# A change to a kernel

A Trainium2 kernel in raw Bass. Each change is traced through the code before it is run; then its result is given, and at the end why.

## The inputs

From the reference program:

~~~python
D_MODEL = 1024
BATCH = 1
SEQ = 256
DEPTH = 1
DEC_BATCH = 8
DEC_SEQ = 1
PAST_LEN = 1024
PAGE_SIZE = 128
SSM_EXPAND = 2
D_INNER = SSM_EXPAND * D_MODEL
SSM_HEAD_DIM = 64
SSM_HEADS = D_INNER // SSM_HEAD_DIM
SSM_GROUPS = 4
SSM_HEADS_PER_GROUP = SSM_HEADS // SSM_GROUPS
D_STATE = 128
CONV_WIDTH = 4
CONV_DIM = D_INNER + 2 * SSM_GROUPS * D_STATE
SSD_CHUNK = 128
ATTN_HEAD_DIM = 64
HEADS_PER_DIL_GROUP = 4
DIL_GROUPS = ((128, 1), (512, 4), (2048, 16))
N_ATTN_HEADS = HEADS_PER_DIL_GROUP * len(DIL_GROUPS)
ATTN_WIDTH = N_ATTN_HEADS * ATTN_HEAD_DIM
ATTN_OUT_WIDTH = HEADS_PER_DIL_GROUP * ATTN_HEAD_DIM
PROJ_SIZES = (D_INNER, CONV_DIM, SSM_HEADS, ATTN_WIDTH, ATTN_WIDTH, ATTN_WIDTH, D_MODEL, D_MODEL)
D_IN_PROJ = D_INNER + CONV_DIM + SSM_HEADS + 3 * ATTN_WIDTH + 2 * D_MODEL
N_EXPERTS = 32
TOP_K = 4
D_FF = D_MODEL
SWIGLU_LIMIT = 7.0
SWIGLU_ALPHA = 1.702
MOE_BLOCK = 128
ALPHA = (2.0 * DEPTH) ** 0.25
BETA = (8.0 * DEPTH) ** -0.25
~~~

The reference program's inputs, by name, type and shape:

~~~text
x_prompt: float32 [1, 256, 1024]
x_sample: float32 [8, 1, 1024]
state_ssm: float32 [1, 8, 32, 64, 128]
state_conv: float32 [1, 8, 3, 3072]
cache_kv_w128: float32 [1, 8, 128, 2, 4, 64]
cache_kv_w512: float32 [1, 8, 512, 2, 4, 64]
cache_kv_w2048: float32 [1, 8, 2048, 2, 4, 64]
w_in: float32 [1, 1024, 9504]
conv_w: float32 [1, 4, 3072]
conv_b: float32 [1, 3072]
dt_bias: float32 [1, 32]
a_log: float32 [1, 32]
d_skip: float32 [1, 32]
ssm_norm_g: float32 [1, 2048]
w_out_ssm: float32 [1, 2048, 1024]
w_out_attn: float32 [1, 256, 1024]
w_out: float32 [1, 1024, 1024]
ln1_g: float32 [1, 1024]
ln1_b: float32 [1, 1024]
w_router: float32 [1, 1024, 32]
b_router: float32 [1, 32]
w_gate_up: float32 [1, 32, 1024, 2048]
b_gate_up: float32 [1, 32, 2048]
w_down: float32 [1, 32, 1024, 1024]
b_down: float32 [1, 32, 1024]
ln2_g: float32 [1, 1024]
ln2_b: float32 [1, 1024]
~~~

## The kernel

This version passes the check below. Parts that the changes do not touch are left out, as marked.

~~~python
from contextlib import ExitStack
import numpy as np
import concourse.bass as bass
from concourse import mybir
F32 = mybir.dt.float32
F32R = mybir.dt.float32r
I32 = mybir.dt.int32
U32 = mybir.dt.uint32
ALU = mybir.AluOpType
ACT = mybir.ActivationFunctionType
X = mybir.AxisListType.X
P = 128
D = 1024
KT = D // P
TP, TS = 256, 8
T = TP + TS
# ... lines 17 to 20 left out
ZT, XT, QT, GT = 16, 24, 18, 16
# ... lines 22 to 24 left out
NT = 74
DT_COL = INNER + CONV_DIM
NH, DH, HG = 12, 64, 4
# ... lines 28 to 36 left out
BLK = 64
MAX_OV = 16
MAX_BLK = NE + MAX_OV
CH = 2048
RING = 5
HL = 4
N_PROJ = 37
N_SSM, N_ATT, N_OUT = 8, 1, 4
# ... lines 45 to 51 left out
NQ, QW = 4, 32
def bc(ap, shape):
    return ap.broadcast_to(shape)
def build(nc, x_prompt, x_sample, state_ssm, state_conv, cache_kv_w128, cache_kv_w512, cache_kv_w2048, w_in,
# ... lines 56 to 64 left out
    def S(name):
        if name not in sems:
            sems[name] = keep.enter_context(nc.semaphore(name))
        return sems[name]
    class Chain:
        def __init__(self, eng, name):
            self.eng, self.sem, self.n = eng, S(name), 0
        def then(self, ins):
            self.n = self.n + 1
            ins.then_inc(self.sem, 1)
            self.eng.wait_ge(self.sem, self.n)
    with keep:
# ... lines 77 to 79 left out
        bank = [psum[:, i, :] for i in range(8)]
# ... lines 81 to 92 left out
        def reached(name):
            s, names = next((s, names) for s, names in STAGES.items() if name in names)
            return S(s), names.index(name) + 1
# ... lines 96 to 104 left out
        with ExitStack() as raw:
            wlow = sb(raw, "wlow", [P, RING, CH], F32R)
        wnat = sb(keep, "wnat", [P, RING, CH])
# ... lines 108 to 117 left out
        def place(words, name, shape, dt=F32):
            with ExitStack() as spot:
                if words:
                    sb(spot, name + "_gap", [P, words])
                return sb(spot, name, shape, dt)
        SM, XB = 0, 912
        QK = XB + XT * T
        ZA = QK + QT * T
        SA = ZA + ZT * T
        XX = SA + 7680
# ... lines 128 to 140 left out
        gates = place(SA, "gates", [P, GT, T])
# ... lines 142 to 145 left out
        x_tok = place(ZA, "x_tok", [P, 3, D])
# ... lines 147 to 151 left out
        rows = place(SA, "rows", [29, CONV_DIM])
        dts = place(SA + 3072, "dts", [HEADS, 8, T])
        bgu_rows = place(SA + 5184, "bgu_rows", [P, 4, P])
        gn_rows = place(SA + 7232, "gn_rows", [ZT, P])
        ctmp = place(HA + 4096, "ctmp", [P, 3, 2, T])
        acb = place(SA, "acb", [P, 3, HPG, P])
        xdt = place(SA + 3072, "xdt", [P, 2, 512])
        xw = place(SA + 4096, "xw", [P, 2, 512])
        btok = place(SA + 5120, "btok", [P, 2, P])
        cbm = place(SA + 5376, "cbm", [P, 2, P])
        ctile = place(SA + 5632, "ctile", [P, HPG, P])
        s0 = place(SA + 6656, "s0", [P, 512])
        hT = place(SA + 7168, "hT", [P, 512])
# ... lines 165 to 177 left out
        rel = place(XB + 4992, "rel", [P, 3 * P])
        ast = place(XB + 5376, "ast", [P, 8, 2, NH])
        pT = place(XB + 5568, "pT", [P, 2, 3 * P])
        reli = relw[:, 0, :].bitcast(I32)
        relb = relw[:, 1, :].bitcast(I32)
        pa = place(HA + 4096, "pa", [P, NH, 3 * P])
        keys01 = place(HA, "keys01", [P, 2, TS, 256])
        vsel2 = place(HA, "vsel2", [P, TS, 256])
        qk = place(QK, "qk", [P, 2, 3, 256])
        pj = place(QK + 1536, "pj", [P, TS, 3, QW])
        sown = place(QK + 2304, "sown", [P, 2, 256])
        own_head = place(QK + 2816, "own_head", [P, NQ])
        own_token = place(QK + 2824, "own_token", [P, NQ])
        qkvs = place(SA + 4224, "qkvs", [TS, QT, P])
        qsplit = place(SA + 4224, "qsplit", [P, 768], F32R)
        oT = place(SA + 6528, "oT", [P, 2, T])
        sst = place(SA + 7056, "sst", [TS, 8, NH])
        stok = place(SA + 7152, "stok", [P, NH, TS])
        sback = place(SA + 7344, "sback", [TS, P])
        vsel1 = place(HA + 2048, "vsel1", [P, TS, 256])
        ss = place(QK + 2832, "ss", [TS, NH, P + 1])
# ... lines 199 to 204 stand in the diff
        wmx = place(XX, "wmx", [P, 2, CH])
        wmh = place(XX + 2 * CH, "wmh", [P, 4, CH])
        lns = place(XX + 6 * CH, "lns", [QW + TS, 2, 512])
        bdn = place(XX + 6 * CH, "bdn", [P, D])[BLK:BLK + NE, :]
        moe = ExitStack()
        xres = sb(moe, "xres", [P, 3, D])
        lnp = sb(moe, "lnp", [P, 2, D])
        fifth_a = sb(moe, "fifth_a", [P, CH])
        sb(moe, "moe_gap", [P, QK - 6144 - D])
        x1 = sb(moe, "x1", [P, 3, D])
        lg = sb(moe, "lg", [P, 3, NE])
        bw = sb(moe, "bw", [P, NE])
        mx = sb(moe, "mx", [P, 3, 8])
        ix = sb(moe, "ix", [P, 3, 8], U32)
        ixf = sb(moe, "ixf", [P, 3, 8])
        gate = sb(moe, "gate", [P, 3, TOPK])
        gsum = sb(moe, "gsum", [P, 3])
        with ExitStack() as behind:
            hu = sb(behind, "hu", [P, 2, KT * QW])
        with ExitStack() as behind:
            ysamp = sb(behind, "ysamp", [QW + TS, 512])
# ... lines 226 to 238 left out
        with ExitStack() as behind:
            gtok = sb(behind, "gtok", [P, TP])
# ... lines 241 to 265 left out
        part_cols = (slice(0, P), slice(P + TS, T), slice(P, P + TS))
        moe.close()
        hturn = place(0, "hturn", [P, 2 * 2 * KT * QW])
        hb = place(D, "hb", [P, 2 * 2 * KT * QW])
        orow_last = place(D, "orow_last", [P, 512])
        gtok_last = place(D + 512, "gtok_last", [P, TP])
        gsam_last = place(D + 512 + TP, "gsam_last", [P, BLK])
        sg = place(2 * D, "sg", [P, 2, KT * QW])
        hst = place(2 * D + 512, "hst", [P, KT, 2, QW])
# ... lines 275 to 280 left out
        def raw_ready(eng, n):
            eng.wait_ge(S(f"raw_landed{n % RING}"), 16 * (n // RING + 1))
        def native_slot(i):
            return (i + 2) % RING
        def native_ready(eng, i):
            eng.wait_ge(S(f"native_landed{native_slot(i)}"), 16 * (i // RING + 1))
        def half_of(ring, m):
            return ring[:, (m // 2) % RING, :].rearrange("p (k n) -> p k n", k=KT)[:, :, (m % 2) * P:(m % 2) * P + P]
# ... lines 289 to 300 left out
        a_scratch = nc.dram_tensor("a_scratch", (HEADS, TP), F32, kind="Internal").ap()
        x_scratch = nc.dram_tensor("x_scratch", (ZT, P, TS), F32, kind="Internal").ap()
        y_scratch = nc.dram_tensor("y_scratch", (ZT, P, TS), F32, kind="Internal").ap()
        def by_pool(m):
            return 30 <= m < 58
        def lows_before(m):
            return sum(by_pool(i) == by_pool(m) for i in range(m + 1))
        def ssm_part(ring, n):
            return ring[:, native_slot(n // 2), (n % 2) * (CH // 2):(n % 2 + 1) * (CH // 2)]
        def cached(gi, kv):
            w, d = DIL[gi]
            n = min(P, PAST // d)
            v = caches[gi][0].rearrange("b (j d) t h e -> j b d t (h e)", d=d)
            return n, v[P - n:P, :, 0, kv, :]
        SSM_SPLIT = (2, 3, 6, 7, 10, 11, 14, 15)
        def ssm_high(n):
            return (wsh[:, 0, :], wsh[:, 1, :], wsh2[:, :])[SSM_SPLIT.index(n) % 3]
        SPLIT_ACT = ("w2", "w3", "z2", "z3", "w6", "w7", "w10", "w11", "w14", "w15")
        SPLIT_DVE = ("z2", "w2", "z3", "w3", "w6", "w7", "w10", "w11", "w14", "w15")
        def high_ready(eng, what):
            eng.wait_ge(S("high_done"), NT + SPLIT_ACT.index(what) + 1)
        def low_ready(eng, what):
# ... lines 323 to 328 stand in the diff
        def in_halves(m):
            return m % PLACES in SPLIT_PLACES
        def moe_half(m, a_):
            if m % PLACES == SPLIT_PLACES[0]:
                return (fifth_a, fifth_b)[a_][:, :]
            if m % PLACES == SPLIT_PLACES[1]:
                return (wnat[:, 4, :], spare[:, 2, :])[a_]
            return moe_slot(m)[:, a_, :]
        def moe_sem(m):
            return S(f"moe_in{m % PLACES}")
        def moe_landed(eng, m, rep=0):
            parts = 2 if in_halves(m) else 1
            eng.wait_ge(moe_sem(m), 16 * parts * (m // PLACES + 1) + 16 * parts * rep)
        def first_chunk(b):
            return PAIR * b - 2
        def gate_up_done(eng, b):
            eng.wait_ge(S("chunk_used"), GU_CH if isinstance(b, int) and b == 0 else PAIR * b + 2)
        block = keep.enter_context(nc.Block())
        @block.sync
        def _(sp):
# ... lines 349 to 383 left out
            for u in range(N_PROJ):
# ... lines 385 to 418 left out
                elif u == 17:
                    with nc.allow_non_contiguous_dma(reason="eight tokens"):
                        sp.wait_ge(S("conv_done"), 12)
                        sp.dma_start(by_feature(x_scratch), xbc[:, X0:X0 + ZT, TP:T]).then_inc(S("xs_out"), 16)
# ... lines 423 to 435 left out
            def native(i):
# ... lines 437 to 440 left out
                dst = wnat[:, native_slot(i), :]
                if i < N_SSM:
                    pair, half = divmod(i, 2)
                    dst = dst.rearrange("p (k c) -> p k c", k=KT)
                    src = w_out_ssm[0, half * D:half * D + D, pair * 256:pair * 256 + 256].rearrange("(k p) c -> p k c", p=P)
                elif i == N_SSM:
                    dst = dst.rearrange("p (a c) -> p a c", a=2)
                    src = w_out_attn[0].rearrange("(a p) c -> p a c", p=P)
                else:
                    r = 256 * (i - N_SSM - N_ATT)
                    dst = dst.rearrange("p (a c) -> p a c", a=2)
                    src = w_out[0, r:r + 256, :].rearrange("(a p) c -> p a c", p=P)
                sp.dma_start(dst, src).then_inc(S(f"native_landed{native_slot(i)}"), 16)
# ... lines 454 to 459 left out
            for gi, (w, _) in enumerate(DIL):
                for kv in range(2):
# ... lines 462 to 465 left out
                    else:
                        sp.dma_start(prompt_kv[gi][0, 0, w - TP:w, kv].rearrange("(t p) h e -> p t (h e)", p=P),
# ... lines 468 to 470 left out
            for i in range(RING, N_SSM + N_ATT + N_OUT):
                native(i)
                move_cache(next(pieces))
                if i < N_SSM:
                    move_cache(next(pieces))
                elif i == N_SSM:
# ... lines 477 to 480 left out
            def gate_up(m, e, j):
                rows_ = wgu[bass.ds(e, 1), j * 256:(j + 1) * 256, :]
                if in_halves(m):
                    for a_ in range(2):
                        sp.dma_start(moe_half(m, a_), rows_.rearrange("e (p a) n -> p (e a) n", a=2)[:, a_, :]).then_inc(
                            moe_sem(m), 16)
                else:
                    sp.dma_start(moe_slot(m).rearrange("p a n -> p (a n)"), rows_.rearrange(
                        "e (p a) n -> p (e a n)", a=2)).then_inc(moe_sem(m), 16)
            def down(m, e, j):
                rows_ = wdn[bass.ds(e, 1), j * 512:(j + 1) * 512, :]
                if in_halves(m):
                    for a_ in range(2):
                        sp.dma_start(moe_half(m, a_).rearrange("p (a n) -> p a n", a=2), rows_.rearrange(
                            "e (p a) n -> p (e a) n", a=4)[:, 2 * a_:2 * a_ + 2, :]).then_inc(moe_sem(m), 16)
                else:
                    sp.dma_start(moe_slot(m).rearrange("p a n -> p (a n)"), rows_.rearrange(
# ... lines 498 to 500 left out
            for m in range(10):
                if m == 2:
                    for piece in pieces:
                        move_cache(piece)
                    sp.wait_ge(S("native_used"), N_SSM)
                elif m == 5:
                    sp.wait_ge(S("branch_b"), KT // 2)
                    sp.wait_ge(S("native_used"), N_SSM + 1)
                elif m == 6:
                    sp.wait_ge(S("native_used"), N_SSM + 3)
                elif m == 7:
                    sp.wait_ge(S("mix_psum"), 3)
# ... lines 513 to 545 left out
            for a_ in range(2):
                sp.dma_start(moe_half(m, a_).rearrange("p (a n) -> p a n", a=2), wdn[bass.ds(last, 1), 0:512, :].rearrange(
                    "e (p a) n -> p (e a) n", a=4)[:, 2 * a_:2 * a_ + 2, :]).then_inc(moe_sem(m + a_), 16)
            sp.wait_ge(S("chunk_used"), m + 2 - PLACES)
            quarter = moe_slot(m + 1).rearrange("p a (c n) -> p (a c) n", c=2)
            for i, c in enumerate((slice(0, 2), slice(2, 3), slice(3, 4))):
                sp.dma_start(quarter[:, c, :], wdn[bass.ds(last, 1), 512:1024, :].rearrange(
                    "e (p a) n -> p (e a) n", a=4)[:, c, :]).then_inc(S(f"moe_last{i}"), 16)
            for t in range(2):
                for half in range(2):
                    cols = slice(512 * half, 512 * half + 512)
                    sp.wait_ge(S("y_ready"), 2 * t + half + 1)
                    sp.dma_start(y_prompt[0, t * P:(t + 1) * P, cols], x1[:, t, cols]).then_inc(S("y_out"), 16)
            sp.wait_ge(S("y_out"), 64)
        @block.gpsimd
        def _(pool):
# ... lines 562 to 584 left out
            def low(m):
                if by_pool(m):
                    pool.wait_ge(S("high_done"), m + 1)
                    g.tensor_tensor(half_of(wlow, m), half_of(wraw, m), high_of(m).bitcast(F32),
                                    ALU.subtract).then_inc(S("low_pool"), 1)
# ... lines 590 to 624 left out
            for gi, (w, _) in enumerate(DIL):
                if w > TP:
                    dst = prompt_kv[gi][0, 0, 0:w - TP].rearrange("(p a) t h e -> p a (t h e)", p=P)
                    g.dma_start(dst, bc(zero[:, :].unsqueeze(1), [P, (w - TP) // P, 512])).then_inc(
                        S("zeros_out"), 16)
            pool.wait_ge(S("native_used"), N_SSM)
            g.memset(blkbase[:, :], 0.0).then_inc(S("pool_z"), 1)
            g.tensor_tensor(strict[:, :], later[:, :], ident[:, :], ALU.subtract).then_inc(S("ecol_ready"), 1)
# ... lines 633 to 645 left out
            def row_in_block(n, e):
                g.tensor_tensor(sl[:, :], slot[:, :, bass.ds(e, 1)].rearrange("p t e -> p (t e)"),
                                bc(blkbase[:, 0:1], [P, 3]), ALU.subtract).then_inc(S("sl_ready"), 1)
# ... lines 649 to 674 left out
        def _(act):
# ... lines 676 to 680 left out
            def high(m):
# ... lines 682 to 684 left out
                a.activation(high_of(m), half_of(wraw, m), ACT.Copy).then_inc(S("high_done"), 1)
            raw_ready(act, 0)
            a.activation(high_of(0)[:, 0:4, :], half_of(wraw, 0)[:, 0:4, :], ACT.Copy).then_inc(S("high_done"), 1)
# ... lines 688 to 697 left out
            def slot(m):
# ... lines 699 to 713 left out
                else:
                    a.activation(gates[:, m - G_AT, :], out, ACT.Sigmoid).then_inc(S("bank_free"), 1)
                if m + HL < NT:
# ... lines 717 to 720 left out
            for u in range(XT // 2):
# ... lines 722 to 729 left out
                if u == 1:
                    act.wait_ge(*reached("acum_ready"))
                    a.activation(dts[:, 4, 0:TP], dts[:, 4, 0:TP], ACT.Exp, scale=-1.0).then_inc(S("dt_exp"), 1)
                    a.activation(hcol[:, 4:5], acum[:, 1, P - 1:P], ACT.Exp).then_inc(S("dt_exp"), 1)
                    a.activation(dts[:, 7, 8:16], dts[:, 3, TP:T], ACT.Exp).then_inc(S("dt_exp"), 1)
# ... lines 735 to 836 left out
            def ssm_split(n):
                native_ready(act, n // 2)
                at = SSM_SPLIT.index(n)
# ... lines 840 to 843 left out
                a.activation(ssm_high(n), ssm_part(wnat, n), ACT.Copy).then_inc(S("high_done"), 1)
            def norm_split(gi):
                act.wait_ge(S("zz_ready"), gi + 1)
                a.activation(zhi[:, 4 * gi:4 * gi + 4, :], zz[:, 4 * gi:4 * gi + 4, :], ACT.Copy).then_inc(S("high_done"), 1)
# ... lines 848 to 901 left out
                    act.wait_ge(*reached("sarg_ready"))
                    a.activation(ss[:, :, :], ss[:, :, :], ACT.Exp).then_inc(stage("sexp_done"), 1)
            act.wait_ge(*reached("ssum_ready"))
            a.activation(sst[:, 3, :], sst[:, 2, :], ACT.Ln).then_inc(stage("sln_done"), 1)
            act.wait_ge(*reached("sdiff_ready"))
            a.activation(sst[:, 5, :], sst[:, 5, :], ACT.Exp).then_inc(stage("sw_done"), 1)
            act.wait_ge(*reached("pj_psum"))
            act.wait_ge(*reached("pj_clear"))
            for gi, (_, d) in enumerate(DIL):
                n = min(P, PAST // d)
                a.activation(pj[0:n, :, gi, 0:HG].rearrange("p b h -> p h b"),
                             bank[0][0:n, 32 * gi:32 * gi + 32].rearrange("p (h b) -> p h b", b=TS),
                             ACT.Copy).then_inc(S("pj_ready"), 1)
            act.wait_ge(S("oT_ready"), 3)
            act.wait_ge(S("kv_out"), 16 * 12)
            act.dma_start(xres[:, 0:2, :], x_prompt[0].rearrange("(t p) d -> p t d", p=P)).then_inc(S("xres_in"), 16)
            act.dma_start(xres[0:TS, 2, :], x_sample.rearrange("b s d -> (b s) d")).then_inc(S("xres_in"), 16)
            act.dma_start(lnp[:, 0, :], ln1_g.broadcast_to([P, D])).then_inc(S("xres_in"), 16)
            act.dma_start(lnp[:, 1, :], ln1_b.broadcast_to([P, D])).then_inc(S("xres_in"), 16)
            act.dma_start(bdn[:, :], b_down[0]).then_inc(S("router_in"), 16)
            def deviation(t, nth, r=None):
# ... lines 923 to 928 stand in the diff
            a.activation(x1T[2][:, :, :], bank[5][:, 0:KT * TS].rearrange("p (k i) -> p k i", k=KT), ACT.Copy).then_inc(
                S("x1T_ready"), 1)
            act.wait_ge(S("x1T_psum"), 2)
            a.activation(x1T[0][:, :, :], psum[:, 6:8, :].rearrange("p b (k i) -> p (b k) i", i=P), ACT.Copy).then_inc(
                S("x1T_ready"), 1)
            act.wait_ge(*reached("lpart0_psum"))
            a.activation(lpart[:, 0:P + TS], bank[4][:, 0:P + TS], ACT.Copy).then_inc(S("lpart_ready"), 1)
            deviation(1, 2)
            for half in range(2):
                act.wait_ge(S("x1T_psum"), 3 + half)
                a.activation(x1T[1][:, 4 * half:4 * half + 4, :], bank[half].rearrange("p (k i) -> p k i", i=P),
                             ACT.Copy).then_inc(S("x1T_ready"), 1)
            act.wait_ge(*reached("lpart1_psum"))
            a.activation(lpart[:, P + TS:T], bank[2][:, 0:P], ACT.Copy).then_inc(S("lpart_ready"), 1)
            act.wait_ge(*reached("gdiff_ready"))
            a.activation(gate[:, :, :], gate[:, :, :], ACT.Exp).then_inc(stage("gexp_done"), 1)
            act.wait_ge(S("x1_done"), 6)
            act.dma_start(lnp[:, 0, :], ln2_g.broadcast_to([P, D])).then_inc(S("ln2_in"), 16)
            act.dma_start(lnp[:, 1, :], ln2_b.broadcast_to([P, D])).then_inc(S("ln2_in"), 16)
            for i, row in enumerate((ln2_g, ln2_b)):
                for half, (at, n) in enumerate(((0, QW), (QW, TS))):
# ... lines 950 to 965 left out
            def gate_rows(b, at=2, tok=gtok, sam=gsam):
                act.wait_ge(S("gt_done"), b + 1)
                a.activation(tok[:, :], bank[at][:, 0:TP], ACT.Copy)
                a.activation(sam[0:BLK, 0:TS], bank[at][0:BLK, TP:T], ACT.Copy)
                a.activation(sam[BLK:P, QW:QW + TS], bank[at][BLK:P, TP:T], ACT.Copy).then_inc(S("gt_ready"), 1)
# ... lines 971 to 986 left out
            own.then(a.activation(st[:, 12:13], st[:, 0:1], ACT.Copy, scale=-1.0 / D))
            deviation(0, 3)
            own.then(a.activation(hturn[:, :], both, ACT.Square, bias=st[:, 12:13], accum_out=st[:, 1:2]))
            own.then(a.activation(st[:, 14:15], st[:, 1:2], ACT.Copy, scale=1.0 / D, bias=EPS))
# ... lines 991 to 1001 left out
        def _(dve):
            v = nc.vector
            own = Chain(dve, "dve_chain")
            for k in range(KT):
                dve.wait_ge(S("xh_done"), k + 1)
                v.tensor_tensor(xl[:, k, :], bank[(k + 4) % 8][:, 0:T], xh[:, k, :].bitcast(F32), ALU.subtract).then_inc(
                    S("xl_done"), 1)
            def low(m):
                if by_pool(m):
                    return
                dve.wait_ge(S("high_done"), m + 1)
                v.tensor_tensor(half_of(wlow, m), half_of(wraw, m), high_of(m).bitcast(F32), ALU.subtract).then_inc(
                    S("low_done"), 1)
            raw_ready(dve, 0)
            own.then(v.tensor_copy(high_of(0)[:, 4:8, :], half_of(wraw, 0)[:, 4:8, :]))
            dve.wait_ge(S("high_done"), 1)
            for ks in (slice(0, 4), slice(4, 8)):
                v.tensor_tensor(half_of(wlow, 0)[:, ks, :], half_of(wraw, 0)[:, ks, :],
                                high_of(0)[:, ks, :].bitcast(F32), ALU.subtract).then_inc(
                                    *((stage("low_half"), 1) if ks.start == 0 else (S("low_done"), 1)))
            low(1)
            dve.wait_ge(*reached("wdt_high"))
            v.tensor_tensor(wdt_l[:, :, :], wdt[:, :, :], wdt_h[:, :, :].bitcast(F32), ALU.subtract).then_inc(
# ... lines 1025 to 1046 left out
            for c in range(2):
                last = v.tensor_scalar(dts[:, 4, c * P:(c + 1) * P], acum[:, c, :], acum[:, c, P - 1:P], None,
                                       ALU.subtract)
            last.then_inc(stage("acum_ready"), 1)
            v.tensor_copy(dts[:, 7, 0:8], dts[:, 2, TP:T]).then_inc(S("dt_ready"), 1)
# ... lines 1052 to 1056 left out
            v.tensor_tensor(dts[:, 5, 0:TP], dts[:, 4, 0:TP], dts[:, 2, 0:TP], ALU.mult).then_inc(S("dt_ready"), 1)
            v.tensor_scalar(dts[:, 6, 0:HEADS], ident[0:HEADS, 0:HEADS], hcol[:, 4:5], None, ALU.mult).then_inc(
                S("dt_ready"), 1)
            def convolve(u):
# ... lines 1061 to 1063 left out
                for m in range(1, CW):
                    for k in range(2):
                        t = ctmp[:, u % 3, k, :]
                        last = v.scalar_tensor_tensor(out=t[:, m:TP], in0=xbc[:, 2 * u + k, 0:TP - m],
                                                      scalar=cs[:, f + k, 3 - m:4 - m], in1=t[:, m:TP], op0=ALU.mult,
# ... lines 1069 to 1071 left out
                t = ctmp[:, u % 3, :, TP:T]
# ... lines 1073 to 1086 left out
            xs_ = xbc[:, X0:X0 + ZT, TP:T]
# ... lines 1088 to 1090 left out
            def ssd_prepare(it):
                gi, c = divmod(it, 2)
                heads = slice(gi * HPG, (gi + 1) * HPG)
# ... lines 1094 to 1109 left out
            def ssd_finish(it):
                gi, c = divmod(it, 2)
                cols = slice(c * P, (c + 1) * P)
# ... lines 1113 to 1116 left out
                for f in range(4):
                    x = xbc[:, X0 + 4 * gi + f, cols]
# ... lines 1119 to 1175 left out
            for i in range(ZT // 2):
                if i == 4:
# ... lines 1178 to 1180 left out
                    v.tensor_tensor(zz[:, :, TP:T], zz[:, :, TP:T], xs_, ALU.mult).then_inc(S("yz_ready"), 1)
                if i in (2, 5):
                    low(64 + i // 5)
                z = zz[:, 2 * i:2 * i + 2, 0:TP]
                last = v.tensor_tensor(z, z, xbc[:, X0 + 2 * i:X0 + 2 * i + 2, 0:TP], ALU.mult)
# ... lines 1186 to 1191 left out
            def mask_of(gi):
# ... lines 1193 to 1200 left out
                own.then(v.scalar_tensor_tensor(out=mk, in0=mk, scalar=NEG, in1=rel[:, :], op0=ALU.mult,
                                                op1=ALU.subtract))
# ... lines 1203 to 1222 left out
            def norm_low(gi):
                high_ready(dve, f"z{gi}")
                v.tensor_tensor(zlo[:, 4 * gi:4 * gi + 4, :], zz[:, 4 * gi:4 * gi + 4, :],
                                zhi[:, 4 * gi:4 * gi + 4, :].bitcast(F32), ALU.subtract).then_inc(S("low_done"), 1)
            def ssm_low(n):
                high_ready(dve, f"w{n}")
                v.tensor_tensor(ssm_part(wlow, n), ssm_part(wnat, n), ssm_high(n).bitcast(F32),
                                ALU.subtract).then_inc(S("low_done"), 1)
            def gated_a(pair):
                dve.wait_ge(S("native_used"), 2 * pair + 2)
                if pair == 0:
                    dve.wait_ge(S("bank_free"), NT)
                ga = gates[:, 2 * pair:2 * pair + 2, :]
                v.tensor_tensor(ga, psum[:, 6:8, 0:T], ga, ALU.mult).then_inc(S("a_read"), 1)
            for h in range(NH):
                if h == 6:
                    dve.wait_ge(*reached("qhi_done"))
                    v.tensor_tensor(qsplit[BLK + QW:BLK + QW + TS, :],
                                    psum[0:TS, 0:2, :].rearrange("p b c -> p (b c)")[:, 0:768],
                                    qsplit[BLK:BLK + TS, :].bitcast(F32), ALU.subtract).then_inc(stage("qlo_ready"), 1)
# ... lines 1243 to 1258 left out
            def merge_weights(st, peak, add, ready):
# ... lines 1260 to 1266 left out
                for gi in range(3):
                    last = v.tensor_tensor(st(5, gi), lse[gi], st(4, 0), ALU.subtract)
# ... lines 1269 to 1302 left out
            merge_weights(ast_of, 1, ALU.subtract, ("aln_done", "adiff_ready", "aw_done"))
# ... lines 1304 to 1331 left out
            v.tensor_tensor(ss[:, :, :], ss[:, :, :], bc(sst[:, 0, :].unsqueeze(2), [TS, NH, P + 1]),
                            ALU.subtract).then_inc(stage("sarg_ready"), 1)
# ... lines 1334 to 1354 left out
            v.tensor_tensor(sown[:, :, :].rearrange("p r (h e) -> p r h e", e=DH),
                            bank[5].rearrange("p (r h e) -> p r h e", r=2, e=DH),
                            bc(own_head[:, :].unsqueeze(1).unsqueeze(3), [P, 2, HG, DH]), ALU.mult).then_inc(
                stage("sown_ready"), 1)
            dve.wait_ge(*reached("so_psum"))
            v.tensor_copy(oT[:, :, TP:T], bank[4][:, 0:2 * TS].rearrange("p (f b) -> p f b", b=TS)).then_inc(
                S("oT_ready"), 1)
            gated_a(3)
            for pair in range(KT // 2):
                dve.wait_ge(S("branch_b"), pair + 1)
                if pair == 0:
                    dve.wait_ge(S("router_w"), 48)
                    v.tensor_tensor(bw[:, :], bank[0][:, 288:288 + NE], br[:, :], ALU.add).then_inc(stage("bw_ready"), 1)
                gb = gates[:, KT + 2 * pair:KT + 2 * pair + 2, :]
                own.then(v.tensor_tensor(gb, psum[:, 2 * pair:2 * pair + 2, 0:T], gb, ALU.mult))
                dve.wait_ge(S("a_read"), pair + 1)
                ga = gates[:, 2 * pair:2 * pair + 2, :]
                v.tensor_tensor(ga, ga, gb, ALU.add).then_inc(S("merge_done"), 1)
            def statistics(t, nth):
                r = P if t < 2 else TS
# ... lines 1375 to 1380 stand in the diff
            own.then(v.memset(ixf[:], -1.0))
            v.memset(mx[:], 0.0)
            v.memset(cnt[:, 3, :], 1.0)
            own.then(v.memset(gsum[:], 1.0))
            own.then(v.tensor_reduce(fold[:, :], ident[:, :].rearrange("p (q e) -> p e q", e=NE), X, ALU.add))
            dve.wait_ge(S("xres_in"), 64)
            dve.wait_ge(S("ecol_ready"), 7)
            dve.wait_ge(*reached("bw_ready"))
            def centred(nth, t):
                r = P if t < 2 else TS
                st = lnst[0:r, t, :]
                dve.wait_ge(S("mix_psum"), nth + 1)
                if t == 2:
                    for q in range(NQ):
                        cols = slice(256 * q, 256 * q + 256)
                        last = v.scalar_tensor_tensor(out=x1[0:r, t, cols], in0=xres[0:r, t, cols], scalar=ALPHA,
                                                      in1=bank[4][QW * q:QW * q + TS, 0:256], op0=ALU.mult, op1=ALU.add)
                    own.then(last)
                for half in range(2):
                    cols = slice(512 * half, 512 * half + 512)
                    if t < 2:
                        own.then(v.scalar_tensor_tensor(out=x1[0:r, t, cols], in0=xres[0:r, t, cols], scalar=ALPHA,
                                                        in1=bank[2 * t + half], op0=ALU.mult, op1=ALU.add))
                    last = v.bn_stats(st[:, 6 * half:6 * half + 6], x1[0:r, t, cols])
                own.then(last)
                statistics(t, nth)
                for half in range(2):
                    cols = slice(512 * half, 512 * half + 512)
                    xs_ = x1[0:r, t, cols]
                    v.scalar_tensor_tensor(out=xs_, in0=xs_, scalar=st[:, 12:13], in1=lnp[0:r, 0, cols],
                                           op0=ALU.subtract, op1=ALU.mult).then_inc(S("x1_rows"), 1)
# ... lines 1412 to 1416 left out
            def normed(t, turned):
                r = P if t < 2 else TS
                for half in range(2):
                    dve.wait_ge(S("x1T_psum"), turned + half if t == 1 else turned)
                    cols = slice(512 * half, 512 * half + 512)
                    xs_ = x1[0:r, t, cols]
                    v.scalar_tensor_tensor(out=xs_, in0=xs_, scalar=lnst[0:r, t, 14:15], in1=lnp[0:r, 1, cols],
                                           op0=ALU.mult, op1=ALU.add).then_inc(S("x1_done"), 1)
            logits = (bank[5][:, P:P + NE], bank[3][:, 0:NE], bank[5][0:TS, P + NE:P + 2 * NE])
            def top(t):
                r = P if t < 2 else TS
                own.then(v.scalar_tensor_tensor(out=lg[0:r, t, :], in0=logits[t], scalar=lnst[0:r, t, 14:15],
                                                in1=bw[0:r, :], op0=ALU.mult, op1=ALU.add))
                own.then(v.max(mx[0:r, t, :], lg[0:r, t, :]))
                own.then(v.max_index(ix[0:r, t, :], mx[0:r, t, :], lg[0:r, t, :]))
                own.then(v.tensor_copy(ixf[0:r, t, :], ix[0:r, t, :]))
            def chosen(lo, hi):
                n = hi - lo
                own.then(v.tensor_tensor(pick[:, lo:hi, :, :], bc(ecol[:, :].unsqueeze(1).unsqueeze(1), [P, n, TOPK, NE]),
                                         bc(ixf[:, lo:hi, 0:TOPK].unsqueeze(3), [P, n, TOPK, NE]), ALU.is_equal))
                v.tensor_reduce(mask[:, lo:hi, :], pick[:, lo:hi, :, :].rearrange("p t j e -> p t e j"), X,
                                ALU.add).then_inc(S("mask_made"), 1)
            def less_top(t):
                r = P if t < 2 else TS
                return v.tensor_scalar(gate[0:r, t, :], mx[0:r, t, 0:TOPK], mx[0:r, t, 0:1], None, ALU.subtract)
            rank, total = bank[6][:, 0:3 * NE].rearrange("p (t e) -> p t e", e=NE), bank[7][:, 0:NE]
            def row_numbers(lo, hi):
                own.then(v.scalar_tensor_tensor(out=sl0[:, lo:hi, :], in0=rank[:, lo:hi, 0:2], scalar=1.0,
                                                in1=mask[:, lo:hi, 0:2], op0=ALU.add, op1=ALU.mult))
# ... lines 1446 to 1451 stand in the diff
            one_over(1, 0)
            normed(2, 1)
            normed(0, 2)
            dve.wait_ge(*reached("logits0_psum"))
            top(0)
            chosen(0, 1)
            centred(2, 1)
            one_over(2, 1)
            top(2)
            dve.wait_ge(S("consts_ready"), 2)
            dve.wait_ge(*reached("rank0_psum"))
            dve.wait_ge(S("mask_made"), 1)
            row_numbers(0, 1)
            first_one_hot(0, oneh, 0, 1).then_inc(stage("oneh_first"), 1)
            normed(1, 3)
            dve.wait_ge(*reached("logits1_psum"))
            top(1)
            chosen(1, 3)
            less_top(0)
            less_top(1)
            less_top(2).then_inc(stage("gdiff_ready"), 1)
# ... lines 1473 to 1485 left out
            own.then(v.tensor_tensor(delta, incl, over_, ALU.subtract))
# ... lines 1487 to 1578 left out
            def less_mean(t, op):
                for half in range(2):
                    cols = slice(512 * half, 512 * half + 512)
                    last = v.scalar_tensor_tensor(out=x1[:, t, cols], in0=bank[3 + 2 * t + half], scalar=lnst[:, t, 12:13],
                                                  in1=lnp[:, 0, cols], op0=op, op1=ALU.mult)
                return last
            def last_rows(t):
                for half in range(2):
                    cols = slice(512 * half, 512 * half + 512)
                    v.scalar_tensor_tensor(out=x1[:, t, cols], in0=x1[:, t, cols], scalar=lnst[:, t, 14:15],
                                           in1=lnp[:, 1, cols], op0=ALU.mult, op1=ALU.add).then_inc(S("y_ready"), 1)
# ... lines 1590 to 1594 left out
            own.then(less_mean(0, ALU.subtract))
# ... lines 1596 to 1607 left out
            own.then(v.scalar_tensor_tensor(out=ysamp[:, :], in0=bank[7][0:both, :], scalar=st[:, 12:13], in1=lns[:, 0, :],
                                            op0=ALU.subtract, op1=ALU.mult))
# ... lines 1610 to 1613 left out
        def _(pe):
# ... lines 1615 to 1630 left out
            def project(m):
# ... lines 1632 to 1634 left out
                if m:
                    pe.wait_ge(S("low_pool" if by_pool(m) else "low_done"), lows_before(m))
                else:
                    pe.wait_ge(*reached("low_half"))
                hi, lo = high_of(m), half_of(wlow, m)
                for k in range(KT):
                    if m == 0 and k == 4:
                        pe.wait_ge(S("low_done"), 1)
                    mm(out, hi[:, k, :], xh[:, k, :], start=(k == 0), stop=False)
                    mm(out, hi[:, k, :], xl[:, k, :], start=False, stop=False)
                    last = mm(out, lo[:, k, :], xh[:, k, :], start=False, stop=(k == KT - 1))
# ... lines 1646 to 1667 left out
            for a_, k in enumerate((2, 3, 5)):
                for c in range(2):
                    src = acum[:, c, :] if k == 3 else dts[:, k, c * P:(c + 1) * P]
                    o = (2 * a_ + c) * HEADS
# ... lines 1672 to 1679 left out
            def ssd_prepare(it):
                gi, c = divmod(it, 2)
                cols = slice(c * P, (c + 1) * P)
# ... lines 1683 to 1689 left out
                for f in range(4):
                    tr(bank[0][:, f * P:(f + 1) * P], xbc[:, X0 + 4 * gi + f, cols], ident[:, :])
                tr(bank[1][:, 0:P], xbc[:, B0 + gi, cols], ident[:, :])
                mm(bank[1][:, P:2 * P], xbc[:, B0 + gi, cols], xbc[:, C0 + gi, cols], start=True, stop=True).then_inc(
# ... lines 1694 to 1724 left out
            def bc_spread(b):
# ... lines 1726 to 1729 left out
                for gi in range(GROUPS):
                    rows_ = slice(QW * gi, QW * gi + QW)
                    one = QW * gi + QW - TS + b
                    last = mm(bank[2 + b % 2][rows_, 0:2 * P], bc(ident[rows_, one:one + 1], [QW, QW]), bcrow[rows_, :],
# ... lines 1734 to 1784 left out
            for gi in range(GROUPS):
                rows_ = slice(QW * gi, QW * gi + QW)
                last = mm(bank[gi][:, 0:T], bc(ident[rows_, QW * gi:QW * gi + 1], [QW, P]), rstd[rows_, :], start=True,
# ... lines 1788 to 1790 left out
            def sample_turns():
                pe.wait_ge(S("zz_ready"), GROUPS)
                for f in range(QT):
                    if f < 16:
                        last = tr(bank[f // 4][0:TS, (f % 4) * P:(f % 4 + 1) * P], qkv[:, f, TP:T], ident[:, :])
                    else:
                        last = mm(bank[0][QW:QW + TS, (f - 16) * P:(f - 15) * P], qkv[:, f, TP:T], ident[:, :],
                                  start=True, stop=True)
                last.then_inc(stage("qkvs_psum"), 1)
            def scores(h):
                if h >= 2:
                    pe.wait_ge(S("score_read"), h - 1)
                rows_ = slice(DH * (h % 2), DH * (h % 2) + DH)
                q, k = qkv[rows_, Q0 + h // 2, :], qkv[rows_, K0 + h // 2, :]
# ... lines 1805 to 1807 left out
            def from_ssm(n):
                pair, r = divmod(n, 4)
                if n == 0:
                    pe.wait_ge(S("bank_free"), NT)
                if r == 0 and pair:
                    pe.wait_ge(S("a_read"), pair)
                if n in SSM_SPLIT:
                    low_ready(pe, f"w{n}")
                    hi, lo = (w.rearrange("p (k n) -> p k n", k=4) for w in (ssm_high(n), ssm_part(wlow, n)))
                else:
                    native_ready(pe, n // 2)
                    w = ssm_part(wnat, n).rearrange("p (k n) -> p k n", k=4)
                for odd in range(2):
                    out, cols = bank[6 + odd][:, 0:T], slice(odd * P, (odd + 1) * P)
                    for k in range(4):
                        f = 4 * r + k
                        if n not in SSM_SPLIT:
                            last = mm(out, w[:, k, cols], zz[:, f, :], start=(f == 0), stop=False)
                            continue
                        mm(out, hi[:, k, cols], zhi[:, f, :], start=(f == 0), stop=False)
                        mm(out, hi[:, k, cols], zlo[:, f, :], start=False, stop=False)
                        last = mm(out, lo[:, k, cols], zhi[:, f, :], start=False, stop=(f == ZT - 1))
# ... lines 1830 to 1842 left out
            def weights_times_v(m):
                hg, gi = divmod(m, 3)
                pe.wait_ge(S("pT_ready"), m + 1)
                rows_ = slice(DH * (hg % 2), DH * (hg % 2) + DH)
                cols = slice((hg // 2) * P, (hg // 2) * P + P)
                vcol = slice((hg % 2) * DH, (hg % 2) * DH + DH)
                vt = kvtok[:, :, 6 + 2 * gi + hg // 2, vcol]
                mm(bank[2][rows_, cols], vt[:, 0, :], pT[:, m % 2, 0:P], start=(gi == 0), stop=(gi == 2))
                mm(bank[3][rows_, cols], vt[:, 0, :], pT[:, m % 2, P:2 * P], start=(gi == 0), stop=False)
                mm(bank[3][rows_, cols], vt[:, 1, :], pT[:, m % 2, 2 * P:3 * P], start=False,
                   stop=(gi == 2)).then_inc(S("pv_done"), 1)
            def query_spread(b):
# ... lines 1855 to 1859 left out
                rows_ = slice(BLK, BLK + QW + TS)
                one = bc(own_rows2[rows_, b:b + 1], [QW + TS, P])
                q = qsplit[rows_, :]
# ... lines 1863 to 1920 left out
            for f in range(2):
                mm(bank[4][:, TS * f:TS * f + TS], selfo[:, f * P:(f + 1) * P], ident[0:TS, 0:TS], start=True, stop=False)
                for r in range(2):
                    last = mm(bank[4][:, TS * f + NQ * r:TS * f + NQ * r + NQ], sown[:, r, f * P:(f + 1) * P],
                              own_token[:, :], start=False, stop=(r == 1))
            last.then_inc(stage("so_psum"), 1)
            def native_rows(i):
                native_ready(pe, i)
                return wnat[:, native_slot(i), :].rearrange("p (a n) -> p a n", a=2)
            from_ssm(15)
            pe.wait_ge(S("router_w"), 48)
            for k in range(KT):
                mm(bank[0][:, 288:288 + NE], bc(lncol[:, k:k + 1], [P, P]), wr[:, k, :], start=(k == 0), stop=(k == KT - 1))
            pe.wait_ge(S("oT_ready"), 3)
            w = native_rows(N_SSM)
            for m in range(KT):
                if m == 6:
                    pe.wait_ge(S("a_read"), 4)
                for a_ in range(2):
                    last = mm(bank[m][:, 0:T], w[:, a_, m * P:(m + 1) * P], oT[:, a_, :], start=(a_ == 0),
                              stop=(a_ == 1))
# ... lines 1942 to 1951 stand in the diff
            for a_ in range(2):
                mix_rows(0, 0, a_)
            pe.wait_ge(S("merge_done"), KT // 2)
            for k in range(KT):
                for q in range(NQ):
                    last = mm(bank[4][QW * q:QW * q + TS, 0:256], gates[:, k, TP:T], w[k // 2][:, k % 2, 256 * q:256 * q + 256],
                              start=(k == 0), stop=(k == KT - 1))
            last.then_inc(S("mix_psum"), 1)
            def turn_rows(t, ks):
                r = P if t < 2 else TS
                for k in ks:
                    at = (bank[6 + k // 4][:, (k % 4) * P:(k % 4 + 1) * P], bank[k // 4][:, (k % 4) * P:(k % 4 + 1) * P],
                          bank[5][:, TS * k:TS * k + TS])[t]
                    last = tr(at, x1[0:r, t, k * P:(k + 1) * P], ident[0:r, 0:r])
                last.then_inc(S("x1T_psum"), 1)
            def logits_part(t, i):
                at = bank[2] if t == 1 else bank[4]
                cols = slice(0, P) if t == 1 else part_cols[t]
                for q in range(NQ):
                    last = mm(at[QW * q:QW * q + QW, cols], wr[:, 4 * i + q, :], x1T[t][:, 4 * i + q, :], start=(i == 0),
                              stop=(i == 1))
# ... lines 1973 to 1992 left out
            for t in range(2):
                for j in range(N_OUT):
                    for a_ in range(2):
                        if t == 1 and j == 3 and a_ == 1:
# ... lines 1997 to 1999 left out
                        if t or j:
                            last = mix_rows(t, j, a_)
                    if j == N_OUT - 1:
                        last.then_inc(S("mix_psum"), 1)
# ... lines 2004 to 2041 left out
            def experts_bias():
# ... lines 2043 to 2047 left out
                for half in range(2):
                    mm(bank[7][QW * half:QW * half + TS, :], gmT[:, TP:T], bdn[:, 512 * half:512 * half + 512],
# ... lines 2050 to 2058 left out
            def gather(n, rows_=oneh, at=0):
                pe.wait_ge(S("oneh_ready"), n + 1)
                for h in range(2):
                    for t in range(3):
                        for q in range(NQ):
                            last = mm(bank[at][q * QW:(q + 1) * QW, 256 * h:256 * h + 256], rows_[:, t, h * QW:(h + 1) * QW],
                                      of_quarter(t, q), start=(t == 0), stop=(t == 2))
                last.then_inc(S("gath_done"), 1)
            def gate_up(b, m0, rep, js=range(GU_CH), x_rows=xst, at=0):
                pe.wait_ge(S("xst_ready"), b + 1)
                for j in js:
                    moe_landed(pe, m0 + j, rep)
                    for a_ in range(2):
                        w = moe_half(m0 + j, a_).rearrange("p (u j q c) -> p q u j c", u=2, j=2, q=NQ)
                        k = 2 * j + a_
# ... lines 2074 to 2078 left out
            def down(b, m0, rep, js=range(DN_CH), at=2, final=False):
                pe.wait_ge(S("hst_ready"), b + 1)
                rows_ = hst_last if final else hst
                if at == 2:
                    pe.wait_ge(S("gt_ready"), b + 1)
                for j in js:
# ... lines 2085 to 2087 left out
                    for c in range(4):
# ... lines 2089 to 2094 left out
                        for half in range(2):
                            col = (c % 2) * D + 512 * half
                            last = mm(bank[at][BLK * half:BLK * half + BLK, :], rows_[:, k, :, :].rearrange("p h r -> p (h r)"),
# ... lines 2098 to 2106 left out
            def combine(b, final, first=False):
# ... lines 2108 to 2111 left out
                for t in range(2):
                    for half in range(2):
                        rows_ = slice(BLK * half, BLK * half + BLK)
                        last = mm(bank[3 + 2 * t + half], tok[rows_, t * P:(t + 1) * P], out[rows_, :], start=first,
# ... lines 2116 to 2157 left out
            def blocks(lo, hi):
                with pe.Fori(lo, hi) as n:
# ... lines 2160 to 2178 left out
_OUTS = ([(1, TP, D), (TS, 1, D), (1, 1, HEADS, HP, NST), (1, 1, CW - 1, CONV_DIM)]
# ... lines 2180 to 2196 left out
~~~

## The check

Each version is built for the chip and then run in the instruction-level simulator with its race detector on. The run must end, and the outputs must be finite and agree with the reference within bounds. A version can fail by a data race, a semaphore race, a deadlock, NaN or inf, wrong values, a read of memory that it has not written, or a refusal by the build. The simulator fills memory that was never written with NaN and refuses most reads of bytes that still belong to an earlier tile.

## Change 1, to the kernel above

~~~diff
--- before.py
+++ after.py
@@ -199,6 +199,9 @@
         zhi = place(XX - 128, "zhi", [P, ZT, T], F32R)
         zlo = place(ZA, "zlo", [P, ZT, T], F32R)
         selfo = place(SM, "selfo", [TS, NH * DH])
+        mix_hi = place(SA + 2176, "mix_hi", [P, 4, D], F32R)
+        gates_hi = place(SA + 6272, "gates_hi", [P, KT // 2, TP], F32R)
+        gates_lo = place(SA + (KT // 2) * T, "gates_lo", [P, KT // 2, T], F32R)
         keys_of = (keys01[:, 0], keys01[:, 1], keys2[:, :, :])
         vsel = (vsel0[:, :, :], vsel1[:, :, :], vsel2[:, :, :])
         own_rows = ident[:, :].rearrange("p (q r) -> p q r", r=QW)
@@ -323,6 +326,16 @@
             eng.wait_ge(S("low_done"), lows_before(NT - 1) + SPLIT_DVE.index(what) + 1)
         def ssm_used(eng, n):
             eng.wait_ge(S("native_used" if n % 2 else "half_used"), n // 2 + 1)
+        MIX_ACT = ("w4", "w5", "g4", "w6", "g6", "w7")
+        MIX_DVE = ("g4", "g6", "w4", "w5", "w6", "w7")
+        def mix_high_ready(eng, what):
+            eng.wait_ge(S("high_done"), NT + len(SPLIT_ACT) + MIX_ACT.index(what) + 1)
+        def mix_low_ready(eng, what):
+            eng.wait_ge(S("low_done"), lows_before(NT - 1) + len(SPLIT_DVE) + MIX_DVE.index(what) + 1)
+        def mix_part(ring, k):
+            return ring[:, native_slot(N_SSM + N_ATT + k // 2), (k % 2) * D:(k % 2 + 1) * D]
+        def mix_high(k):
+            return mix_hi[:, (3, 2, 0, 1)[k - 4], :]
         def moe_slot(m):
             return (wmh[:, 0:2, :], wmh[:, 2:4, :], whm[:, 0:2, :], wmx[:, :, :], None, wnat[:, 0:2, :], wnat[:, 2:4, :],
                     spare[:, 0:2, :], None)[m % PLACES]
@@ -923,6 +936,21 @@
                 r = r or (P if t < 2 else TS)
                 act.wait_ge(S("var_ready"), nth + 2)
                 a.activation(lnst[0:r, t, 14:15], lnst[0:r, t, 14:15], ACT.Sqrt).then_inc(S("std_done"), 1)
+            def mix_split(k):
+                native_ready(act, N_SSM + N_ATT + k // 2)
+                if k > 5:
+                    act.wait_ge(S("merge_done"), k - 3)
+                a.activation(mix_high(k), mix_part(wnat, k), ACT.Copy).then_inc(S("high_done"), 1)
+            def gates_split(k):
+                act.wait_ge(S("merge_done"), k // 2 + 1)
+                act.wait_ge(S("branch_b"), KT // 2)
+                a.activation(gates_hi[:, k - 4:k - 2, :], gates[:, k:k + 2, 0:TP], ACT.Copy).then_inc(S("high_done"), 1)
+            mix_split(4)
+            mix_split(5)
+            gates_split(4)
+            mix_split(6)
+            gates_split(6)
+            mix_split(7)
             deviation(2, 0)
             deviation(0, 1)
             act.wait_ge(S("x1T_psum"), 1)
@@ -1375,6 +1403,16 @@
                 st = lnst[0:r, t, :]
                 own.then(v.bn_aggr(st[:, 12:14], st[:, 0:12]))
                 v.tensor_scalar(st[:, 14:15], st[:, 13:14], EPS, None, ALU.add).then_inc(S("var_ready"), 1)
+            def mix_low(k):
+                mix_high_ready(dve, f"w{k}")
+                v.tensor_tensor(mix_part(wlow, k), mix_part(wnat, k), mix_high(k).bitcast(F32),
+                                ALU.subtract).then_inc(S("low_done"), 1)
+            def gates_low(k):
+                mix_high_ready(dve, f"g{k}")
+                v.tensor_tensor(gates_lo[:, k - 4:k - 2, 0:TP], gates[:, k:k + 2, 0:TP],
+                                gates_hi[:, k - 4:k - 2, :].bitcast(F32), ALU.subtract).then_inc(S("low_done"), 1)
+            gates_low(4)
+            gates_low(6)
             for z in (x1[:, 2, :], lg[:], gate[:], pick[:], mask[:]):
                 last = v.memset(z, 0.0)
             own.then(last)
@@ -1446,6 +1484,9 @@
             def first_one_hot(n, at, lo, hi):
                 return v.tensor_tensor(at[:, lo:hi, :], bc(iota64[:, :].unsqueeze(1), [P, hi - lo, BLK]),
                                        bc(sl0[:, lo:hi, n:n + 1], [P, hi - lo, BLK]), ALU.is_equal)
+            dve.wait_ge(S("mix_psum"), 1)
+            for k in range(4, KT):
+                mix_low(k)
             centred(0, 2)
             centred(1, 0)
             one_over(0, 2)
@@ -1942,10 +1983,19 @@
                 if m % 2:
                     last.then_inc(S("branch_b"), 1)
             def mix_rows(t, j, a_):
+                k = 2 * j + a_
+                rows_ = slice(t * P, t * P + P)
+                if t == 0 and k >= 4:
+                    mix_low_ready(pe, f"w{k}")
                 for half in range(2):
-                    last = mm(bank[2 * t + half], gates[:, 2 * j + a_, t * P:t * P + P],
-                              w[j][:, a_, 512 * half:512 * half + 512], start=(j == 0 and a_ == 0),
-                              stop=(j == N_OUT - 1 and a_ == 1))
+                    out, cols = bank[2 * t + half], slice(512 * half, 512 * half + 512)
+                    if k < 4:
+                        last = mm(out, gates[:, k, rows_], w[j][:, a_, cols], start=(k == 0), stop=False)
+                        continue
+                    hi, lo = mix_high(k)[:, cols], mix_part(wlow, k)[:, cols]
+                    mm(out, gates_hi[:, k - 4, rows_], hi, start=False, stop=False)
+                    mm(out, gates_lo[:, k - 4, rows_], hi, start=False, stop=False)
+                    last = mm(out, gates_hi[:, k - 4, rows_], lo, start=False, stop=(k == KT - 1))
                 return last
             w = [native_rows(N_SSM + N_ATT + j) for j in range(N_OUT)]
             pe.wait_ge(S("merge_done"), 1)
~~~

### Trace

1. The diff, in order.
   - Placement: `mix_hi` at SA+2176 (4096 words), `gates_hi` at SA+6272 (1024 words), `gates_lo` at SA+1056 (1056 words).
   - Helpers: `MIX_ACT` and `MIX_DVE` orders on `high_done` and `low_done`, plus `mix_part` and `mix_high`.
   - ACT: four `mix_split`, two `gates_split`.
   - DVE: `gates_low(4)` and `gates_low(6)`, then after `mix_psum` 1 four `mix_low`.
   - PE: `mix_rows` uses three split matmuls for k>=4, in banks 0 to 3.

2. Addresses. `gates` takes SA..SA+4224, with a row of 264 words. `gates_lo` starts at 4*264=1056, so its rows 0..3 are exactly gates rows 4..7. Each write is `gates_lo[:, k - 4:k - 2, 0:TP]` from `gates[:, k:k + 2, 0:TP]`, element for element in place. Columns TP:T are left alone, so the sample matmul's `gates[:, k, TP:T]` still reads whole values. The byte sets of write and read are disjoint, so their concurrency does no harm.

3. Does `mix_hi` destroy live gates? Slots are (3,2,0,1) for k=4..7.
   - k=4 takes SA+5248..6272 and k=5 takes SA+4224..5248, both past `gates`.
   - k=6 takes 2176..3200 and k=7 takes 3200..4224, over the `gb` rows.
   - `gb` pair p covers 2112+528p up to 2640+528p. Slot 0 therefore meets pairs 0, 1 and 2 (pair 2 begins at 3168), and slot 1 meets pairs 2 and 3.
   - The guard `act.wait_ge(S("merge_done"), k - 3)` gives 3 for k=6 and 4 for k=7. `merge_done` is on the add that reads `gb`, so each guard is exact.

4. The attention leftovers from SA+4224 up to the end of `gates_hi` (7296) are `qkvs` (to 6528), `qsplit` (to 4992), `oT` (6528..7056), `sst` (7056..7152) and `stok` (7152..7248). `mix_split(4)` follows ACT's `oT_ready` 3 and `kv_out` 16*12. The third `oT_ready` comes from DVE after `so_psum`, at the end of sample attention, so the `qkvs` and `qsplit` readers shown are behind it. `gates_hi` (6272..7296) covers `oT`, which PE reads in the branch_b loop. `act.wait_ge(S("branch_b"), KT // 2)` waits for the m=7 matmul, and the Trainium skill's tensor engine page says matmuls complete in program order. `oT` is dead by then. `zhi` begins at XX-128=SA+7552, above the end of `gates_hi`.

5. Is wlow storage available to `mix_part(wlow, k)`? `wlow` is allocated inside `with ExitStack() as raw`, and `wnat` directly after that block ends, with the same shape. They read as the same bytes, and the in-place use in `ssm_low` agrees. So `mix_low` overwrites native weights: k=4,5 in slot native_slot(11)=13%5=3, k=6,7 in slot native_slot(12)=4.
   - Readers of the whole weights are ACT's `mix_split` and PE's sample matmuls on `w[k // 2]`.
   - The first is closed by `mix_high_ready`.
   - The second is closed by `dve.wait_ge(S("mix_psum"), 1)`, because the first `mix_psum` increment sits on the last sample matmul.
   - The two `mix_rows(0, 0, a_)` calls before it have k=0,1 and do not touch these slots.

6. Arrival of the weights. For i=11 slot 3 has had loads 1, 6 and 11, and `native_ready` asks 16*3=48. For i=12 slot 4 has had 2, 7 and 12, also 48. The counts agree.

7. `high_done` order: ACT issues w4, w5, g4, w6, g6, w7, the order of `MIX_ACT`, from base NT+10=84. Waits are w4 85, w5 86, g4 87, w6 88, g6 89, w7 90. `low_done`: projections on DVE number 74-28=46, and ten SPLIT_DVE entries give 56. DVE then does g4=57, g6=58, w4..w7=59..62, the order of `MIX_DVE`. The earlier splits end with w15 before this code: PE's `from_ssm(15)` needs its low, and its result precedes `gated_a(3)`. Each semaphore has one engine making increments here, in order.

8. Data readiness for gates. `gates_split(4)` waits `merge_done` 3, which covers pair 2 (rows 4,5); `gates_split(6)` waits 4, which covers rows 6,7. DVE reads `gates` again in `gates_low`. The Trainium skill's vector page warns that the DRAIN does not make a same-engine read-after-write safe. The round trip through `merge_done`, ACT and `high_done` supplies the wait.

9. PE: for t=0 and k=4 the wait is `low_done` 59. That implies g4 and g6 lows (57, 58), and DVE had waited for `high_done` 89 before g6. So all of `gates_hi`, `gates_lo` and the k=4 weights are ready. k=7 waits 62, after `high_done` 90. With t=1 the same PE queue has already passed these waits.

10. Could the three engines form a cycle?
    - ACT needs `merge_done` 4, `branch_b` 4 and native 12. These come before the new DVE waits and before PE's mix loop.
    - DVE `gates_low` needs only ACT. Its memsets follow, then `mix_psum` 1.
    - PE's sample matmuls need `merge_done` 4 and no low part.
    - DVE then gives w4..w7, PE finishes t=0, and `centred(1, 0)` gets `mix_psum` 2. ACT's `deviation(2, 0)` comes after w7, which waits for nothing DVE does later.
    No cycle shows. PE lines 1973 to 1992 are left out, but the lows need nothing after `mix_psum` 1.

11. Accumulation flags. Each bank 2t+half gets start at k=0, False up to k=6, and stop on the low-weight product of k=7. Fp32 and F32R matmuls share a group, as `from_ssm` does with its unsplit parts; PSUM holds fp32 either way. The products hi*hi, lo*hi and hi*lo leave out only lo*lo, which is small. The matmul computes `lhsT.T @ rhs`, and gates halves stay stationary while weight halves move. N=512 fits one bank.

12. Legality: ACT and DVE write F32R tiles in SBUF from partition 0, so each F32R operand has a writer under an F32R name. Subtractions bitcast the high half to F32. No fresh high-water mark arises below XX.

13. Reuse after the mixing. The load m=6 writes wnat slots 2 and 3 after `native_used` N_SSM+3. Its increments are in left-out lines around the loop, but `mix_rows` still returns its last matmul, the one reading `lo`. m=7 and m=8 come after `mix_psum` 3, issued on the final matmul, so slot 4 is safe, and `spare` is safe even if it overlies these tiles.

14. Does another moe tile lie over SA+2176..7296 before the mixing ends? The printed ones from `xres` through `gsum` end near word 10535, well below SA=16224. The places of `pick`, `mask`, `x1T`, `whm` and `fifth_b` are left out. Those that fall in old `gates` rows 0..7 had to be guarded already; the area above SA+4224 was formerly free at this time, so it remains the unproven part. No printed line shows a collision.

15. Weighing: no fault follows from the printed lines. The riskiest new access is the in-place `mix_low` over weights that the sample matmuls read whole, and `dve.wait_ge(S("mix_psum"), 1)` closes it. The residue of doubt is in the unseen placements of step 14. The forecast is that the version passes.

Verdict before the run: it passes the check (chance of passing: 80 in 100).

### Result

The version passed the check.

## Why change 1 passed

A near version read memory that it had not written, or went out of bounds:

~~~text
RuntimeError: Attempt to read data for sbuf tensor gates (id: 44) accessed memory that's potentially conflicting with
  - mix_hi (line 78, 
~~~

From that version to this one:

~~~diff
--- before.py
+++ after.py
@@ -200,5 +200,5 @@
         zlo = place(ZA, "zlo", [P, ZT, T], F32R)
         selfo = place(SM, "selfo", [TS, NH * DH])
-        mix_hi = place(SA + 2112, "mix_hi", [P, 4, D], F32R)
+        mix_hi = place(SA + 2176, "mix_hi", [P, 4, D], F32R)
         gates_hi = place(SA + 6272, "gates_hi", [P, KT // 2, TP], F32R)
         gates_lo = place(SA + (KT // 2) * T, "gates_lo", [P, KT // 2, T], F32R)
@@ -940,5 +940,5 @@
                 native_ready(act, N_SSM + N_ATT + k // 2)
                 if k > 5:
-                    act.wait_ge(S("merge_done"), 2 * (k - 5))
+                    act.wait_ge(S("merge_done"), k - 3)
                 a.activation(mix_high(k), mix_part(wnat, k), ACT.Copy).then_inc(S("high_done"), 1)
             def gates_split(k):
~~~

The easiest place to break is `mix_hi`, laid over the tail of `gates`. `gates` ends at SA+16*264 = SA+4224. With base SA+2176 the 1024-word slots start at 2176, 3200, 4224 and 5248. Slots 2 and 3 (k=5, 4) lie wholly past `gates`, so their copies need no `merge_done` wait. Slot 0 (k=6) reaches 3200, 32 words into `gb` pair 2, which starts at 3168. Slot 1 (k=7) meets pairs 2 and 3. `act.wait_ge(S("merge_done"), k - 3)` asks 3 and 4, exactly enough.

In the near version the base was SA+2112, so slot 2 was 4160..5184 and covered the last 64 words of row 15, columns 200 to 263. `mix_split(5)` has no `merge_done` wait, so it could write there before DVE's `gb` product of pair 3 read them. The message names a read of `gates` conflicting with `mix_hi`. That k=5 made the write is likely, since the visible text does not name it. The old guards `2 * (k - 5)` gave 2 and 4, enough for the old slots 0 and 1. The shift brings pair 2 into slot 0, hence the new guard. The base SA+2176 with the old guard: not run.

The deciding rule, that the simulator refuses most reads that meet bytes taken by another tile, comes from the message and the stated check.

On a chip. No chip run of this version is shown, and a pass in the simulator leaves that open.

The trace in hindsight. Step 3 decided it: slots 2 and 3 past 4224, guards 3 and 4 exact; these recount correctly, as do 85 to 90 and 57 to 62 in step 7. The near version's fault is the one step 3 rules out, although step 15 names the in-place `mix_low` as riskiest. Step 14 is false in calling the area above SA+4224 "the unproven part": SA+2176..4224 is newly held by `mix_hi` too, over rows that were dead after the merge, and was equally unproven. Its "formerly free" is a guess, since `oT` at 6528..7056 is read until `branch_b` reaches 4. Steps 13 and 14 rested on left-out lines. The pass settles the placement doubt for the simulator only.

To carry over. When a new multi-slot tile is laid over the tail of a live one, compute every slot's bounds against the old tile's end and rows, and check that each overlapping slot's writer waits for the last reader of those rows; repeat it whenever the base moves.
